# A change to a kernel

A Trainium2 kernel in Tile for eight cores. Each change is traced through the code before it is run; then its result is given, and at the end why.

## The inputs

From the reference program:

~~~python
D_MODEL = 1024
BATCH = 1
SEQ = 1024
DEPTH = 1
DEC_BATCH = 1
DEC_SEQ = 1024
PAST_LEN = 128
HEAD_DIM = 64
N_HEADS_A = D_MODEL // (2 * HEAD_DIM)
N_HEADS_B = D_MODEL // (2 * HEAD_DIM)
N_KV_B = N_HEADS_B // 4
WIDTH_A = N_HEADS_A * HEAD_DIM
WIDTH_B = N_HEADS_B * HEAD_DIM
MIX_WIDTH = WIDTH_A + WIDTH_B
KV_WIDTH_B = N_KV_B * HEAD_DIM
IN_COLS = 3 * WIDTH_A + WIDTH_B + 2 * KV_WIDTH_B
IN_SPLITS = (WIDTH_A, 2 * WIDTH_A, 3 * WIDTH_A, 3 * WIDTH_A + WIDTH_B, 3 * WIDTH_A + WIDTH_B + KV_WIDTH_B)
DILATED_PATTERNS = ((128, 1), (512, 4), (2048, 16))
N_MEM = 256
N_HEADS_MEM = 4
HEAD_DIM_MEM = D_MODEL // N_HEADS_MEM
D_FF = 2816
CONV_W = 3
GRID_W = 64
ROPE_THETA = 10000.0
Q_BLOCK = 128
LN_EPS = 1e-5
RMS_EPS = 1e-6
kernel_name = 'hybrid_dilated_axial_gqa_encoder'
_first_inputs = setup_float32
_narrow_inputs = setup_float32
~~~

The reference program's inputs, by name, type and shape, before any split over the cores:

~~~text
x_prompt: bfloat16 [1, 1024, 1024]
x_sample: bfloat16 [1, 1024, 1024]
mem_prompt: bfloat16 [1, 256, 1024]
mem_sample: bfloat16 [1, 256, 1024]
w_in: bfloat16 [1, 1024, 2304]
q_norm_g: bfloat16 [1, 64]
k_norm_g: bfloat16 [1, 64]
out_norm_a: bfloat16 [1, 512]
out_norm_b: bfloat16 [1, 512]
w_o: bfloat16 [1, 1024, 1024]
ln1_g: bfloat16 [1, 1024]
ln1_b: bfloat16 [1, 1024]
wc_q: bfloat16 [1, 1024, 1024]
wc_k: bfloat16 [1, 1024, 1024]
wc_v: bfloat16 [1, 1024, 1024]
wc_o: bfloat16 [1, 1024, 1024]
ln2_g: bfloat16 [1, 1024]
ln2_b: bfloat16 [1, 1024]
w_up: bfloat16 [1, 1024, 5632]
conv_w: bfloat16 [1, 3, 2816]
conv_b: bfloat16 [1, 2816]
w_down: bfloat16 [1, 2816, 1024]
ln3_g: bfloat16 [1, 1024]
ln3_b: bfloat16 [1, 1024]
~~~

## The kernel

This version passes the check below. Parts that the changes do not touch are left out, as marked.

~~~python
import math
import ml_dtypes
import numpy as np
import concourse.bass as bass
from concourse import mybir
F32 = mybir.dt.float32
BF = mybir.dt.bfloat16
F16 = mybir.dt.float16
ACT = mybir.ActivationFunctionType
ALU = mybir.AluOpType
AX = mybir.AxisListType
GROUP = [list(range(8))]
CORES = ("core_a", "core_b", "hbm")
NEG = -1.0e30
ALPHA = 2.0 ** 0.25
NFF = 22
def input_shard_spec():
    row = (None, CORES, None)
    col = (None, None, CORES)
    return {"wc_k": col, "wc_v": col, "x_prompt": row, "x_sample": row, "mem_prompt": row, "mem_sample": row}
def _rope(pos, dim):
    inv = 10000.0 ** (-np.arange(0, dim, 2, dtype=np.float64) / dim)
    ang = pos[:, None] * inv[None, :]
    return np.cos(ang), np.sin(ang)
# ... lines 25 to 31 left out
    cc, sc = _rope(t % 64, 32)
    cb = np.concatenate([cr, cr, cc, cc], 1)
    sb = np.concatenate([sr, -sr, sc, -sc], 1)
    def lay(m):
        return np.ascontiguousarray(m.reshape(8, 128, 64).transpose(1, 0, 2))
    tac, tas = lay(ca).astype(bf), lay(sa).astype(bf)
    tbc, tbs = lay(cb).astype(np.float32), lay(sb).astype(np.float32)
    p = np.arange(128)[:, None]
    x = np.arange(256)[None, :]
    def band(d):
        return np.where(np.abs(d) <= 64, 0.0, NEG)
# ... lines 43 to 57 left out
    masks = np.concatenate([ms, mt4, m23], 1).astype(bf)
    return dict(tac=tac, tas=tas, tbc=tbc, tbs=tbs, masks=masks,
                sel=sel.astype(bf), idb=np.eye(128).astype(bf), idh=np.eye(128).astype(np.float16))
def inst(i):
    return getattr(i, "ins", i)
class K:
    def __init__(self, tc, ins, outs):
        self.tc, self.nc, self.ins, self.outs = tc, tc.nc, ins, outs
        self.flip = 0
    def load(self, out, in_):
        return self.nc.sync.dma_start(out=out, in_=in_)
    def evac(self, out, in_, eng=None):
        if eng is None:
            self.flip += 1
            eng = "v" if self.flip % 2 else "s"
        if eng == "v":
            self.nc.vector.tensor_copy(out, in_)
        else:
            self.nc.scalar.copy(out, in_)
    def s2(self):
        return self.pw.tile([128, 1024], F32, name="s2", tag="S2", bufs=2)
    def p1(self, shape, dtype=F32):
        return self.ps.tile(shape, dtype, name="p1", tag="P1", bufs=1)
    def a1(self, shape, dtype=F32):
        return self.ps.tile(shape, dtype, name="a1", tag="A1", bufs=3)
    def consts(self):
        nc, ins = self.nc, self.ins
        tb = _tables()
        cp = self.cp
        self.idb = cp.tile([128, 128], BF, name="idb")
        self.idh = cp.tile([128, 128], F16, name="idh")
        self.load(self.idb[:], nc.inline_tensor(tb["idb"], "c_idb")[:, :])
        self.tb = tb
    def att_consts(self):
        nc, tb, ap = self.nc, self.tb, self.ap
        ins = self.ins
        self.tac = ap.tile([128, 8, 64], BF, name="tac")
        self.tas = ap.tile([128, 8, 64], BF, name="tas")
        cb = ap.tile([128, 8, 64], F32, name="cb", tag="P12", bufs=2)
        sb = ap.tile([128, 8, 64], F32, name="sb", tag="P12", bufs=2)
        self.load(cb[:], nc.inline_tensor(tb["tbc"], "c_tbc")[:, :, :])
        self.load(sb[:], nc.inline_tensor(tb["tbs"], "c_tbs")[:, :, :])
        gb = ap.tile([128, 128], BF, name="gb")
        self.load(gb[:, 0:64], ins["q_norm_g"][0].partition_broadcast(128))
        self.load(gb[:, 64:128], ins["k_norm_g"][0].partition_broadcast(128))
        self.tbc = ap.tile([128, 8, 128], F32, name="tbc")
        self.tbs = ap.tile([128, 8, 128], F32, name="tbs")
        for t, base in ((self.tbc, cb), (self.tbs, sb)):
            for z in range(2):
                c = slice(64 * z, 64 * z + 64)
                nc.vector.scalar_tensor_tensor(t[:, :, c], base[:], (1.0, 8.0)[z], gb[:, c].unsqueeze(1).to_broadcast([128, 8, 64]),
                                               op0=ALU.mult, op1=ALU.mult)
        self.load(self.tac[:], nc.inline_tensor(tb["tac"], "c_tac")[:, :, :])
        self.load(self.tas[:], nc.inline_tensor(tb["tas"], "c_tas")[:, :, :])
        self.load(self.idh[:], nc.inline_tensor(tb["idh"], "c_idh")[:, :])
        self.masks = ap.tile([128, 7, 256], BF, name="masks")
        self.load(self.masks[:], nc.inline_tensor(tb["masks"], "c_masks")[:, :, :])
        self.sel = ap.tile([128, 4, 4, 128], BF, name="sel")
        self.load(self.sel[:], nc.inline_tensor(tb["sel"], "c_sel")[:, :, :, :])
        self.nhalf = self.cp.tile([128, 16], F32, name="nhalf")
        nc.vector.memset(self.nhalf[:], -0.5)
    def load_win(self):
        nc, ins = self.nc, self.ins
        pid = nc.sync.partition_id()
        w = ins["w_in"][0].rearrange("(k p) n -> p k n", p=128)
        self.win = self.ap.tile([128, 8, 384], BF, name="win")
        grp = pid // 4
        offs = [pid * 64, 512 + pid * 64, 1024 + pid * 64, 2176 + grp * 64, 1536 + pid * 64, 2048 + grp * 64]
        for j, o in enumerate(offs):
            self.load(self.win[:, :, 64 * j:64 * j + 64], w[:, :, bass.ds(o, 64)])
    def own_x(self):
        nc, ins, cp = self.nc, self.ins, self.cp
        self.xown = []
        for n in ("x_prompt", "x_sample"):
            xo = cp.tile([128, 1024], BF, name="xown", tag="xo", bufs=2)
            self.load(xo[:], ins[n][0])
            self.xown.append(xo)
    def own_mem(self):
        self.mo = []
        for n in ("mem_prompt", "mem_sample"):
            mo = self.wp.tile([32, 1024], BF, name="mo", tag="x1", bufs=2)
            self.load(mo[:], self.ins[n][0])
            self.mo.append(mo)
    def gather(self, dst, src):
        with self.tc.collective(replica_groups=GROUP, shared_outs=[dst], sems=1) as cc:
            (r,) = cc.sems
            inc = cc.remote_dma_broadcast_einops(dst, src, remote_sem=r, repeat="R p f -> S p R f")
            cc.wait_inc(r, inc, acquire=[dst])
    def transpose_x(self, b):
        nc = self.nc
        xT = self.cp.tile([128, 8, 1024], BF, name="xT", tag="kva" if b == 0 else "wco", bufs=1)
        ps = self.a1([128, 8, 128], BF)
        for k in range(8):
            nc.tensor.transpose(ps[:, k, :], self.xown[b][:, 128 * k:128 * k + 128], self.idb[:])
        own = self.wp.tile([128, 1024], BF, name="xTo", tag="tT", bufs=3)
        self.evac(own[:], ps[:].rearrange("p k t -> p (k t)"), "v")
        self.gather(xT[:], own[:])
        return xT
    def transpose_mem(self):
        nc = self.nc
        ps = self.a1([128, 8, 2, 32], BF)
        for b in range(2):
            for k in range(8):
                nc.tensor.transpose(ps[:, k, b, :], self.mo[b][:, 128 * k:128 * k + 128], self.idb[0:32, 0:32])
        own = self.wp.tile([128, 512], BF, name="mTo", tag="tT", bufs=3)
        self.evac(own[:], ps[:].rearrange("p k b t -> p (k b t)"), "v")
        self.memT = self.cp.tile([128, 8, 512], BF, name="memT", tag="wq", bufs=1)
        self.gather(self.memT[:], own[:])
    def proj_tiles(self, b):
        nc, ap = self.nc, self.ap
        pa = ap.tile([128, 8, 257], BF, name="pa", tag="pa", bufs=2)
        nc.gpsimd.memset(pa[:, :, 256:257], 1.0)
        qkA = ap.tile([128, 8, 128], BF, name="qkA", tag="qkA", bufs=2)
        qkB = ap.tile([128, 8, 128], F16, name="qkB", tag="qkB", bufs=2)
        self.pj.append((pa, qkA, qkB, {}))
    def proj_mm(self, b, i, n):
        nc = self.nc
        pa, _, _, qkfs = self.pj[b]
        h, o = i // 4, i % 4
        if o == 0:
            qkfs[h] = self.ap.tile([128, 4, 128], F32, name="qkf", tag="qkf", bufs=2)
        qkf = qkfs[h]
        p3 = self.s2()[:].rearrange("p (j n) -> p j n", j=2) if n == 2 else self.a1([128, 1, 384])[:]
        for j in range(n):
            for k in range(8):
                nc.tensor.matmul(p3[:, j, 0:384], lhsT=self.xT[b][:, i + j, 128 * k:128 * k + 128],
                                 rhs=self.win[:, k, :], start=(k == 0), stop=(k == 7))
        nc.scalar.copy(qkf[:, o:o + n, :], p3[:, :, 256:384])
        nc.scalar.copy(pa[:, i:i + n, 0:256], p3[:, :, 0:256])
    def rope(self, b, h):
        nc, ap = self.nc, self.ap
        pa, qkA, qkB, qkfs = self.pj[b]
        qkf = qkfs[h]
        i4 = slice(4 * h, 4 * h + 4)
        sq = ap.tile([128, 4, 128], F32, name="sq", tag="sq", bufs=1)
        nc.scalar.activation(sq[:], qkf[:], ACT.Square)
        u = ap.tile([128, 4, 128], F32, name="u", tag="u", bufs=1)
        w = ap.tile([128, 4, 128], F32, name="w", tag="w", bufs=1)
        nc.vector.tensor_tensor(u[:], qkf[:], self.tbc[:, i4, :], op=ALU.mult)
        ss = ap.tile([128, 8], F32, name="ss", tag="ss", bufs=2)
        nc.vector.tensor_reduce(ss[:], sq[:].rearrange("p i (n e) -> p (i n) e", n=2), axis=AX.X, op=ALU.add)
        rs = ap.tile([128, 8], F32, name="rs", tag="rs", bufs=2)
        nc.vector.tensor_scalar(ss[:], ss[:], 64.0e-6, None, op0=ALU.add)
        nc.gpsimd.tensor_tensor(rs[:], ss[:], self.nhalf[:, 0:8], op=ALU.pow)
        nc.vector.tensor_tensor(w[:], qkf[:], self.tbs[:, i4, :], op=ALU.mult)
        v = lambda t: t[:].rearrange("p i (m h e) -> p (i m) h e", m=4, h=2)
        nc.vector.tensor_tensor(v(u)[:, :, 0, :], v(u)[:, :, 0, :], v(w)[:, :, 1, :], op=ALU.add)
        nc.vector.tensor_tensor(v(u)[:, :, 1, :], v(u)[:, :, 1, :], v(w)[:, :, 0, :], op=ALU.add)
        nc.vector.tensor_tensor(qkB[:, i4, :].rearrange("p i (n e) -> p (i n) e", n=2),
                                u[:].rearrange("p i (n e) -> p (i n) e", n=2),
                                rs[:].unsqueeze(2).to_broadcast([128, 8, 64]), op=ALU.mult)
    def rope_a(self, b, h):
        nc, ap = self.nc, self.ap
        pa, qkA, _, _ = self.pj[b]
        i4 = slice(4 * h, 4 * h + 4)
        ua = ap.tile([128, 4, 128], BF, name="ua", tag="ua", bufs=1)
        wa = ap.tile([128, 4, 128], BF, name="wa", tag="wa", bufs=1)
        qk4 = lambda t: t.rearrange("p i (n e) -> p i n e", n=2)
        for o, tb in ((ua, self.tac), (wa, self.tas)):
            nc.vector.tensor_tensor(qk4(o[:]), qk4(pa[:, i4, 0:128]), tb[:, i4, :].unsqueeze(2).to_broadcast([128, 4, 2, 64]), op=ALU.mult)
        va = lambda t: t.rearrange("p i (n h e) -> p (i n) h e", n=2, h=2)
        o = va(qkA[:, i4, :])
        nc.vector.tensor_tensor(o[:, :, 0, :], va(ua[:])[:, :, 0, :], va(wa[:])[:, :, 1, :], op=ALU.add)
        nc.vector.tensor_tensor(o[:, :, 1, :], va(ua[:])[:, :, 1, :], va(wa[:])[:, :, 0, :], op=ALU.add)
    def qk_trans(self, b, h):
        nc = self.nc
        _, qkA, qkB, _ = self.pj[b]
        qTB, kTB, qTA, kTA = self.qk[b]
        for src_, ident, dt, qT, kT in ((qkB, self.idh, F16, qTB, kTB), (qkA, self.idb, BF, qTA, kTA)):
            ps = self.a1([128, 4, 128], dt)
            for t in range(4):
                nc.tensor.transpose(ps[:, t, :], src_[:, 4 * h + t, :], ident[:])
            pf = ps[:].rearrange("p i t -> p (i t)")
            nc.scalar.mul(qT[0:64, 512 * h:512 * h + 512], pf[0:64, :], 1.0 if dt == F16 else 0.125)
            nc.vector.tensor_copy(kT[0:64, 512 * h:512 * h + 512], pf[64:128, :])
            if h == 0 and dt == BF:
                nc.vector.tensor_copy(kT[0:64, 1024:1088], pf[64:128, 0:64])
    def qk_tiles(self):
        nc, ap = self.nc, self.ap
        self.qk = []
        for b in range(2):
            st = []
            for dt, wrap in ((F16, 0), (BF, 64)):
                qT = ap.tile([128, 1024], dt, name="qT", tag="qT%d" % wrap, bufs=2)
                kT = ap.tile([128, 1024 + wrap], dt, name="kT", tag="kT%d" % wrap, bufs=2)
                nc.gpsimd.memset(qT[64:128, :], 0.0)
                nc.gpsimd.memset(kT[64:128, :], 0.0)
                nc.gpsimd.memset(kT[64:65, :], 1.0)
                st += [qT, kT]
            self.qk.append(st)
    def neg_half(self, dst, neg, ident, h, strided=False):
        nc = self.nc
        ps = self.a1([65, 512])
        for a in range(4):
            if strided:
                o, n = ps[64:65, a:512:4], 2 * a + h
            else:
                o, n = ps[64:65, 128 * a:128 * a + 128], 4 * h + a
            nc.tensor.matmul(o, lhsT=neg[:, n:n + 1], rhs=ident[:], start=True, stop=True)
        nc.scalar.copy(dst[64:65, 512 * h:512 * h + 512], ps[64:65, :])
    def b_max(self, b, h, a):
        nc, ap = self.nc, self.ap
        qT, kT = self.qk[b][0:2]
        st = self.at[b]
        if a == 0:
            st["m"] = ap.tile([128, 4], F32, name="mB", tag="mB", bufs=2)
            if h == 0:
                st["neg"] = ap.tile([128, 8], F16, name="negB", tag="negB", bufs=2)
        m = st["m"]
        i = 4 * h + a
        ps = self.s2()
        for z in range(2):
            nc.tensor.matmul(ps[:, 512 * z:512 * z + 512], lhsT=qT[:, 128 * i:128 * i + 128],
                             rhs=kT[:, 512 * z:512 * z + 512], start=True, stop=True)
        if a % 2 == 1:
            sc = ap.tile([128, 1024], BF, name="sc", tag="sc", bufs=2)
            nc.scalar.copy(sc[:], ps[:])
            nc.vector.tensor_scalar(sc[:], sc[:], NEG, None, op0=ALU.max, op1=ALU.max, accum_out=m[:, a:a + 1])
        else:
            nc.vector.tensor_reduce(m[:, a:a + 1], ps[:], axis=AX.X, op=ALU.max)
        if a == 3:
            nc.vector.tensor_scalar(st["neg"][:, 4 * h:4 * h + 4], m[:], -1.0, None, op0=ALU.mult)
    def b_neg(self, b, h):
        self.neg_half(self.qk[b][0], self.at[b]["neg"], self.idh, h)
    def b_exp(self, b, h, j):
        nc = self.nc
        qT, kT = self.qk[b][0:2]
        if h == 0 and j == 0:
            self.PB[b] = self.cp.tile([128, 8, 1024], BF, name="PB", tag=("wo", "wco")[b], bufs=1)
        ps = self.s2()
        for z in range(2):
            i = 2 * j + z
            nc.tensor.matmul(ps[:, 512 * z:512 * z + 512], lhsT=kT[:, 128 * i:128 * i + 128],
                             rhs=qT[:, 512 * h:512 * h + 512], start=True, stop=True)
        nc.scalar.activation(self.PB[b][:, 2 * j:2 * j + 2, 512 * h:512 * h + 512], ps[:].rearrange("p (z n) -> p z n", z=2), ACT.Exp)
    def b_pv(self, b, h):
# ... lines 294 to 296 left out
        for a in range(4):
            i = 4 * h + a
            for j in range(8):
                nc.tensor.matmul(o[:, a, :], lhsT=self.PB[b][:, j, 128 * i:128 * i + 128],
                                 rhs=pa[:, j, 192:257], start=(j == 0), stop=(j == 7))
        rd = ap.tile([128, 4], F32, name="rdB", tag="rdB", bufs=2)
        nc.vector.reciprocal(rd[:], o[:, :, 64])
        nc.vector.tensor_tensor(osend[:, 4 * h:4 * h + 4, 64:128], o[:, :, 0:64],
                                rd[:].unsqueeze(2).to_broadcast([128, 4, 64]), op=ALU.mult)
    def a_max(self, b, g):
        nc, ap = self.nc, self.ap
        qT, kT = self.qk[b][2:4]
        st = self.at[b]
        if g == 0:
            st["mA"] = ap.tile([128, 16], F32, name="mA", tag="mA", bufs=2)
        m = st["mA"]
        junk = ap.tile([128, 256], BF, name="junk", tag="junk", bufs=2)
        ps = self.a1([128, 2, 256])
        masks = []
        for j in range(2):
            s = 2 * (g % 4) + j
            if g < 4:
                w0 = min(max(128 * s - 64, 0), 768)
                lhsT, rhs = qT[:, 128 * s:128 * s + 128], kT[:, w0:w0 + 256]
                mask = self.masks[:, 0 if s == 0 else 2 if s == 7 else 1, :]
            else:
                r, h = s // 2, s % 2
                lhsT, rhs = qT[:, 512 * h + r:512 * h + 512:4], kT[:, r:1024:4]
                mask = self.masks[:, 5 + h, :]
            nc.tensor.matmul(ps[:, j, :], lhsT=lhsT, rhs=rhs, start=True, stop=True)
            masks.append(mask)
        for j in range(2):
            nc.vector.tensor_tensor_reduce(junk[:], ps[:, j, :], masks[j], 1.0, NEG, ALU.add, ALU.max,
                                           m[:, 2 * g + j:2 * g + j + 1])
        if g == 7:
            st["negA"] = neg = ap.tile([128, 16], BF, name="negA", tag="negA", bufs=2)
            nc.vector.tensor_scalar(neg[:], m[:], -1.0, None, op0=ALU.mult)
            st["qT2"] = qT2 = self.wp.tile([128, 1024], BF, name="qT2", tag="x1", bufs=2)
            nc.vector.tensor_copy(qT2[:], qT[:])
    def a_neg(self, b, i):
        st = self.at[b]
        if i < 2:
            self.neg_half(st["qT2"], st["negA"][:, 8:16], self.idb, i, True)
        else:
            self.neg_half(self.qk[b][2], st["negA"][:, 0:8], self.idb, i - 2)
    def a_exp(self, b, g):
        nc, ap, idb, mk = self.nc, self.ap, self.idb, self.masks
        qT, kT = self.qk[b][2:4]
        st = self.at[b]
        if g == 4:
            st["P12"] = ap.tile([128, 16, 256], BF, name="P12", tag="P12", bufs=2)
        qT2 = st["qT2"]
        ps = self.a1([128, 2, 256])
        for j in range(2):
            s = 2 * (g % 4) + j
            if g >= 4:
                r, c = s // 2, s % 2
                parts = [(slice(0, 256), kT[:, 512 * c + r:512 * c + 512:4], qT2[:, r:1024:4], 5 + c)]
            elif s == 0:
                parts = [(slice(0, 128), kT[:, 960:1088], qT[:, 896:1024], 3),
                         (slice(128, 256), kT[:, 960:1088], qT[:, 0:128], 3)]
            else:
                parts = [(slice(0, 256), kT[:, 128 * s - 64:128 * s + 64], qT[:, 128 * s - 128:128 * s + 128], 4)]
            for c_, lhsT, rhs, mi in parts:
                nc.tensor.matmul(ps[:, j, c_], lhsT=idb[:], rhs=mk[:, mi, c_], start=True, stop=False)
                nc.tensor.matmul(ps[:, j, c_], lhsT=lhsT, rhs=rhs, start=False, stop=True)
        nc.scalar.activation(st["P12"][:, 2 * g:2 * g + 2, :], ps[:], ACT.Exp)
    def a_values(self, b):
        nc, ap, idb = self.nc, self.ap, self.idb
        pa = self.pj[b][0]
        ps = self.a1([128, 8, 64])
        nc.tensor.matmul(ps[0:64, 0, :], lhsT=idb[:, 64:128], rhs=pa[:, 7, 128:192], start=True, stop=True)
        nc.tensor.matmul(ps[0:64, 1:8, :], lhsT=idb[:, 64:128], rhs=pa[:, 0:7, 128:192], start=True, stop=True)
        nc.tensor.matmul(ps[64:128, :, :], lhsT=idb[:, 0:64], rhs=pa[:, :, 128:192], start=True, stop=True)
        vsh = ap.tile([128, 8, 65], BF, name="vsh", tag="vsh", bufs=2)
        nc.gpsimd.memset(vsh[:, :, 64:65], 1.0)
        self.evac(vsh[:, :, 0:64], ps[:], "s")
        ps = self.a1([128, 8, 64])
        for r in range(4):
            for a in range(4):
                nc.tensor.matmul(ps[32 * a:32 * a + 32, 2 * r:2 * r + 2, :], lhsT=idb[:, r::4],
                                 rhs=pa[:, a::4, 128:192], start=True, stop=True, tile_position=(0, 32 * a))
        vcl = ap.tile([128, 8, 65], BF, name="vcl", tag="vcl", bufs=2)
        nc.gpsimd.memset(vcl[:, :, 64:65], 1.0)
        self.evac(vcl[:, :, 0:64], ps[:], "s")
        self.at[b]["vsh"], self.at[b]["vcl"] = vsh, vcl
    def a_class(self, b, q):
        nc, ap = self.nc, self.ap
        st = self.at[b]
        if q == 0:
            st["oc"] = ap.tile([128, 8, 66], BF, name="oc", tag="oc", bufs=2)
            nc.gpsimd.tensor_copy(st["oc"][:, :, 65], st["negA"][:, 8:16])
        oc, P2, vcl = st["oc"], st["P12"][:, 8:16, :], st["vcl"]
        o = self.a1([128, 4, 65])
        for j in range(4):
            n = 4 * q + j
            r, h = n // 2, n % 2
            for c in range(2):
                nc.tensor.matmul(o[:, j, :], lhsT=P2[:, 2 * r + c, 128 * h:128 * h + 128],
                                 rhs=vcl[:, 2 * r + c, :], start=(c == 0), stop=(c == 1))
        self.evac(oc[:, 4 * q:4 * q + 4, 0:65], o[:], "s")
    def a_final(self, b, h):
        nc, ap = self.nc, self.ap
        st, osend = self.at[b], self.osend[b]
        P1, oc, neg, vsh = st["P12"][:, 0:8, :], st["oc"], st["negA"], st["vsh"]
        if 1:
            on = self.a1([128, 4, 66])
            for a in range(4):
                for r in range(4):
                    nc.tensor.matmul(on[:, a, :], lhsT=self.sel[:, r, a, :], rhs=oc[:, 2 * r + h, :],
                                     start=(r == 0), stop=(r == 3))
            o = self.a1([128, 4, 65])
            for a in range(4):
                i = 4 * h + a
                nc.tensor.matmul(o[:, a, :], lhsT=P1[:, i, 128:256], rhs=vsh[:, i, :], start=True, stop=False)
                s = (i + 1) % 8
                nc.tensor.matmul(o[:, a, :], lhsT=P1[:, s, 0:128], rhs=vsh[:, s, :], start=False, stop=True)
            mn = ap.tile([128, 4], F32, name="mn", tag="mn", bufs=2)
            d = ap.tile([128, 2, 4], F32, name="d", tag="d", bufs=2)
            n1 = neg[:, 4 * h:4 * h + 4]
            nc.vector.tensor_tensor(mn[:], n1, on[:, :, 65], op=ALU.min)
            nc.vector.tensor_tensor(d[:, 0], mn[:], n1, op=ALU.subtract)
            nc.vector.tensor_tensor(d[:, 1], mn[:], on[:, :, 65], op=ALU.subtract)
            wt = ap.tile([128, 2, 4], F32, name="wt", tag="wt", bufs=2)
            nc.scalar.activation(wt[:], d[:], ACT.Exp)
            t1 = ap.tile([128, 2, 4, 65], F32, name="t1", tag="t1", bufs=1)
            nc.vector.tensor_tensor(t1[:, 1], on[:, :, 0:65], wt[:, 1].unsqueeze(2).to_broadcast([128, 4, 65]), op=ALU.mult)
            nc.vector.tensor_tensor(t1[:, 0], o[:], wt[:, 0].unsqueeze(2).to_broadcast([128, 4, 65]), op=ALU.mult)
            nc.vector.tensor_tensor(t1[:, 0], t1[:, 0], t1[:, 1], op=ALU.add)
            rd = ap.tile([128, 4], F32, name="rdA", tag="rdA", bufs=2)
            nc.vector.reciprocal(rd[:], t1[:, 0, :, 64])
            nc.vector.tensor_tensor(osend[:, 4 * h:4 * h + 4, 0:64], t1[:, 0, :, 0:64],
                                    rd[:].unsqueeze(2).to_broadcast([128, 4, 64]), op=ALU.mult)
    def exchange(self, osend, mix):
        with self.tc.collective(replica_groups=GROUP, shared_outs=[mix[:]], sems=1) as cc:
            (r,) = cc.sems
            inc = cc.remote_dma_broadcast_einops(mix[:], osend[:], remote_sem=r, rearrange="R p S f -> S p R f")
            cc.wait_inc(r, inc, acquire=[mix[:]])
    def mem_load(self):
        ins = self.ins
        self.wkv = self.wp.tile([128, 2, 8, 128], BF, name="wkv", tag="z", bufs=1)
        self.load(self.wkv[:, 0], ins["wc_k"][0].rearrange("(k p) n -> p k n", p=128))
        self.load(self.wkv[:, 1], ins["wc_v"][0].rearrange("(k p) n -> p k n", p=128))
    def mem_kv(self, step):
        nc = self.nc
        memT = self.memT[:].rearrange("p r (k b t) -> p k b r t", k=8, b=2)
        if step == 0:
            self.kva = self.cp.tile([128, 8, 1024], BF, name="kva", tag="kva", bufs=1)
            self.kv = self.wp.tile([128, 1024], BF, name="kv", tag="nat", bufs=3)
            self.vt = self.wp.tile([128, 512], BF, name="vt", tag="nat", bufs=3)
        kv, vt = self.kv, self.vt
        if step < 2:
            o = (kv[:, 0:512], vt[:])[step]
            for b in range(2):
                ps = self.a1([128, 8, 32])
                for k in range(8):
                    nc.tensor.matmul(ps[:], lhsT=self.wkv[:, step, k, :], rhs=memT[:, k, b], start=(k == 0), stop=(k == 7))
                self.evac(o[:, 256 * b:256 * b + 256], ps[:].rearrange("p r t -> p (r t)"), "s")
        elif step == 2:
            ps = self.a1([128, 512], BF)
            for i in range(4):
                nc.tensor.transpose(ps[:, 128 * i:128 * i + 128], vt[:, 128 * i:128 * i + 128], self.idb[:])
            self.evac(kv[:, 512:1024], ps[:], "s")
        else:
            self.gather(self.kva[:], kv[:])
    def transpose8(self, src, dst):
        ps = self.a1([128, 8, 128], BF)
        for k in range(8):
            self.nc.tensor.transpose(ps[:, k, :], src[:, 128 * k:128 * k + 128], self.idb[:])
        self.evac(dst, ps[:], "v")
    def norm_half(self, st, h, x, ps):
        nc, wp = self.nc, self.wp
        if h == 0:
            st["z"] = wp.tile([128, 1024], F32, name="z", tag="z", bufs=1)
            st["bn"] = wp.tile([128, 2, 6], F32, name="st", tag="st", bufs=2)
        hs = slice(512 * h, 512 * h + 512)
        nc.vector.scalar_tensor_tensor(st["z"][:, hs], x[:, hs], ALPHA, ps, op0=ALU.mult, op1=ALU.add)
        nc.vector.bn_stats(st["bn"][:, h, :], st["z"][:, hs])
    def norm_rest(self, st, g, bb, out, done=None):
        nc, wp, z = self.nc, self.wp, st["z"]
        mv = wp.tile([128, 2], F32, name="mv", tag="mv", bufs=2)
        nc.vector.bn_aggr(mv[:], st["bn"][:].rearrange("p a b -> p (a b)"))
        rs = wp.tile([128, 1], F32, name="rsl", tag="rsl", bufs=2)
        nc.vector.tensor_scalar(rs[:], mv[:, 1:2], 1e-5, None, op0=ALU.add)
        nc.gpsimd.tensor_tensor(rs[:], rs[:], self.nhalf[:, 0:1], op=ALU.pow)
        n = wp.tile([128, 1024], BF, name="n", tag="nat", bufs=3)
# ... lines 483 to 489 left out
    def row_half(self, aT, w, h):
        ps = self.a1([128, 512])
        for k in range(8):
            self.nc.tensor.matmul(ps[:], lhsT=aT[:, k, :], rhs=w[:, k, 512 * h:512 * h + 512], start=(k == 0), stop=(k == 7))
        return ps[:]
    def tT(self, name):
        return self.wp.tile([128, 8, 128], BF, name=name, tag="tT", bufs=3)
    def nat(self, name, shape=(128, 1024)):
        return self.wp.tile(list(shape), BF, name=name, tag="nat", bufs=3)
    def p_rms(self, b):
        nc, wp, mix, st = self.nc, self.wp, self.mixes[b], self.po[b]
        ss = wp.tile([128, 2], F32, name="ssp", tag="ssp", bufs=2)
        rs = wp.tile([128, 2], F32, name="rsp", tag="rsp", bufs=2)
        jk = self.nat("jk", (128, 8, 64))
        for t in range(2):
            i = nc.scalar.activation(jk[:], mix[:, :, 64 * t:64 * t + 64], ACT.Square, accum_out=ss[:, t:t + 1])
        self.chain = [i] * 3
        nc.vector.tensor_scalar(ss[:], ss[:], 1.0 / 512, 1e-6, op0=ALU.mult, op1=ALU.add)
        nc.gpsimd.tensor_tensor(rs[:], ss[:], self.nhalf[:, 0:2], op=ALU.pow)
        st["rs"] = rs
    def p_scale(self, b):
        nc, mix, st = self.nc, self.mixes[b], self.po[b]
        st["mn"] = mn = self.nat("mn_")
        for t in range(2):
            nc.vector.scalar_tensor_tensor(mn[:, 512 * t:512 * t + 512].rearrange("p (r e) -> p r e", r=8),
                                           mix[:, :, 64 * t:64 * t + 64], st["rs"][:, t:t + 1],
                                           self.gab[:, 512 * t:512 * t + 512].rearrange("p (r e) -> p r e", r=8),
                                           op0=ALU.mult, op1=ALU.mult)
    def p_trans(self, b, src, name):
        st = self.po[b]
        st[name] = self.tT(name)
        self.transpose8(st[src], st[name][:])
    def p_wo(self, b, h):
        st = self.po[b]
        self.norm_half(st, h, self.xown[b], self.row_half(st["mT"], self.wo, h))
    def p_ln1(self, b):
        st = self.po[b]
        st["x1"] = self.wp.tile([128, 1024], BF, name="x1", tag="x1", bufs=2)
        self.norm_rest(st, self.ln["ln1_g"], self.ln["ln1_b"], st["x1"])
    def p_wq(self, b, u):
        nc, st = self.nc, self.po[b]
        if u == 0:
            st["qT"] = self.tT("cqT")
        ps = self.a1([128, 4, 128])
        for j in range(4):
            e = 4 * u + j
            for k in range(8):
                nc.tensor.matmul(ps[:, j, :], lhsT=self.wq[:, k, 128 * e:128 * e + 128], rhs=st["x1T"][:, k, :],
                                 start=(k == 0), stop=(k == 7))
        self.evac(st["qT"][:, 4 * u:4 * u + 4, :], ps[:], "s")
    def p_s(self, b, u):
        nc, wp, st, kva = self.nc, self.wp, self.po[b], self.kva
        if u == 0:
            st["m"] = wp.tile([128, 4], F32, name="mC", tag="mC", bufs=2)
            st["den"] = wp.tile([128, 4], F32, name="denC", tag="denC", bufs=2)
            st["P"] = self.nat("PC", (128, 4, 256))
        m, den, P, qT = st["m"], st["den"], st["P"], st["qT"]
        ps = self.a1([128, 2, 256])
        for j in range(2):
            h = 2 * u + j
            for z in range(2):
                nc.tensor.matmul(ps[:, j, :], lhsT=qT[:, 2 * h + z, :], rhs=kva[:, 2 * h + z, 256 * b:256 * b + 256],
                                 start=(z == 0), stop=(z == 1))
        nc.vector.tensor_reduce(m[:, 2 * u:2 * u + 2], ps[:], axis=AX.X, op=ALU.max)
        nc.vector.tensor_scalar(m[:, 2 * u:2 * u + 2], m[:, 2 * u:2 * u + 2], -1.0 / 16, None, op0=ALU.mult)
        for j in range(2):
            h = 2 * u + j
            nc.scalar.activation(P[:, h, :], ps[:, j, :], ACT.Exp, bias=m[:, h:h + 1], scale=1.0 / 16,
                                 accum_out=den[:, h:h + 1])
    def p_pn(self, b):
        nc, st = self.nc, self.po[b]
        nc.vector.reciprocal(st["den"][:], st["den"][:])
        Pn = self.nat("PnC", (128, 4, 256))
        for h in range(4):
            nc.vector.tensor_scalar(Pn[:, h, :], st["P"][:, h, :], st["den"][:, h:h + 1], None, op0=ALU.mult)
        st["Pn"] = Pn[:].rearrange("p h m -> p (h m)")
        self.p_trans(b, "Pn", "PT")
    def p_pv(self, b, u):
        nc, st, kva = self.nc, self.po[b], self.kva
        if u == 0:
            st["oT"] = self.tT("coT")
        ps = self.a1([128, 4, 128])
        for j in range(4):
            e = 4 * u + j
            for mt in range(2):
                c = 512 + 128 * (2 * b + mt)
                nc.tensor.matmul(ps[:, j, :], lhsT=kva[:, e, c:c + 128], rhs=st["PT"][:, 2 * (e // 2) + mt, :],
                                 start=(mt == 0), stop=(mt == 1))
        self.evac(st["oT"][:, 4 * u:4 * u + 4, :], ps[:], "s")
    def p_wco(self, b, h):
        st = self.po[b]
        self.norm_half(st, h, st["x1"], self.row_half(st["oT"], self.wco, h))
    def p_ln2(self, b):
        st = self.po[b]
        st["x2"] = self.cp.tile([128, 1024], BF, name="x2", tag="xo", bufs=2)
        self.norm_rest(st, self.ln["ln2_g"], self.ln["ln2_b"], st["x2"])
    def p_halo(self, b):
        nc, wp, st = self.nc, self.wp, self.po[b]
        x2T = st["x2T"] = wp.tile([128, 8, 130], BF, name="x2T", tag="mix", bufs=2)
        self.transpose8(st["x2"], x2T[:, :, 1:129])
        he = wp.tile([128, 16], BF, name="he", tag="he", bufs=2)
        nc.vector.tensor_copy(he[:].rearrange("p (k s) -> p k s", s=2), x2T[:, :, 1:129:127])
        hb = self.hb[b]
        with self.tc.collective(replica_groups=GROUP, shared_outs=[hb[:]], sems=1) as cc:
            (r,) = cc.sems
            inc = cc.remote_dma_broadcast_einops(hb[:, 1:9, :], he[:], remote_sem=r, repeat="R p f -> S p R f")
            cc.wait_inc(r, inc, acquire=[hb[:]])
    def p_edges(self, b):
        nc, x2T, pid = self.nc, self.po[b]["x2T"], self.vpid
        h4 = self.hb[b][:].rearrange("p s (k c) -> p s k c", c=2)
        nc.vector.tensor_copy(x2T[:, :, 0:1], h4[:, bass.ds(pid, 1), :, 1:2].rearrange("p s k c -> p (s k) c"))
        nc.vector.tensor_copy(x2T[:, :, 129:130], h4[:, bass.ds(pid + 2, 1), :, 0:1].rearrange("p s k c -> p (s k) c"))
    def load_wup(self):
        ins, fp = self.ins, self.fp
        wu = ins["w_up"][0].rearrange("(k p) n -> p k n", p=128)
        self.wup = []
        for f0 in range(0, NFF, 3):
            n = 128 * min(3, NFF - f0)
            w = fp.tile([128, 8, 2, n], BF, name="wup%d" % f0)
            for z in range(2):
                for k in (0, 4):
                    self.load_after(w[:, k:k + 4, z, :], wu[:, k:k + 4, 2816 * z + 128 * f0:2816 * z + 128 * f0 + n])
            self.wup.append(w)
    def load_after(self, out, in_):
        i = self.load(out, in_)
        q = self.chain
        sync = mybir.DependencyInfo(mybir.DependencyClass.Sync, mybir.DependencyReason.DATA)
        self.tc.add_manual_dep(inst(i), inst(q[-3]).name, sync, reason="load order")
        q.append(i)
    def f_mm(self, b, f0):
        nc, st = self.nc, self.po[b]
        x2T, w = st["x2T"], self.wup[f0 // 3]
        if f0 == 0:
            st["hT"] = self.fp.tile([128, NFF, 128], BF, name="hT", tag="hT", bufs=2)
        nf = min(3, NFF - f0)
        gp = self.pw.tile([128, 3, 130], F32, name="gp", tag="G", bufs=2)
        vp = self.pw.tile([128, 3, 128], F32, name="vp", tag="V", bufs=2)
        for o, z, xs in ((gp, 0, slice(0, 130)), (vp, 1, slice(1, 129))):
            for j in range(nf):
                for k in range(8):
                    nc.tensor.matmul(o[:, j, :], lhsT=w[:, k, z, 128 * j:128 * j + 128], rhs=x2T[:, k, xs],
                                     start=(k == 0), stop=(k == 7))
        st["f", f0] = gp, vp
    def f_conv(self, b, f0):
        nc, st = self.nc, self.po[b]
        gp, vp = st["f", f0]
        cg = self.fp.tile([128, 3, 128], F32, name="cg", tag="cg", bufs=2)
        fs = [(j, lambda i, f=f0 + j: self.cw[:, 22 * i + f:22 * i + f + 1]) for j in range(min(3, NFF - f0))]
        for j, cw in fs:
            nc.scalar.activation(cg[:, j, :], gp[:, j, 1:129], ACT.Identity, bias=cw(3), scale=cw(1))
        for i in (0, 2):
            for j, cw in fs:
                nc.vector.scalar_tensor_tensor(cg[:, j, :], gp[:, j, i:i + 128], cw(i), cg[:, j, :], op0=ALU.mult, op1=ALU.add)
        st["f", f0] = cg, vp
    def f_act(self, b, f0):
        nc, st = self.nc, self.po[b]
        cg, vp = st["f", f0]
        nf = min(3, NFF - f0)
        ge = self.fp.tile([128, 3, 128], BF, name="ge", tag="ge", bufs=1)
        nc.scalar.activation(ge[:, 0:nf, :], cg[:, 0:nf, :], ACT.Gelu)
        nc.vector.tensor_tensor(st["hT"][:, f0:f0 + nf, :], ge[:, 0:nf, :], vp[:, 0:nf, :], op=ALU.mult)
    def down(self, b, n):
        st = self.po[b]
        ps = self.p1([128, 512]) if n == 0 else self.a1([128, 512])
        for f in range(NFF):
            self.nc.tensor.matmul(ps[:], lhsT=st["hT"][:, f, :], rhs=self.wdn(f)[:, 512 * n:512 * n + 512],
                                  start=(f == 0), stop=(f == NFF - 1))
        self.norm_half(st, n, st["x2"], ps[:])
    def finish(self, b):
        nc, wp, st = self.nc, self.wp, self.po[b]
        y = wp.tile([128, 1024], BF, name="y", tag="nat", bufs=3)
        out = self.outs[b][0].rearrange("(i p) d -> p i d", p=128)
        def send(h, hs):
            ya = self.fp.tile([128, 8, 512], BF, name="ya", tag="wup%d" % (3 * (2 * b + h)), bufs=1)[:]
            with self.tc.collective(replica_groups=GROUP, shared_outs=[ya], sems=1) as cc:
                (r,) = cc.sems
                inc = cc.remote_dma_broadcast_einops(ya, y[:, hs], remote_sem=r, repeat="R p f -> S p R f")
                cc.wait_inc(r, inc, acquire=[ya])
            self.load(out[:, :, hs], ya)
        self.norm_rest(st, self.ln["ln3_g"], self.ln["ln3_b"], y, send)
    def attention(self):
        wp = self.wp
        c = lambda f, *a: (lambda: f(*a))
        run = lambda items: [f() for f in items]
        def weave(*lists):
            n = max(len(l) for l in lists)
            out = []
            for i in range(n):
                for l in lists:
                    lo, hi = len(l) * i // n, len(l) * (i + 1) // n
                    out += l[lo:hi]
            return out
        def head(b):
            m = [c(self.b_max, b, 0, a) for a in range(4)]
            am = [c(self.a_max, b, g) for g in range(2)]
            return [c(self.a_values, b)] + m + am + [c(self.b_neg, b, 0)]
        def mid(b):
            out = []
            for i in range(4):
                out += [c(self.a_max, b, 2 + i), c(self.b_exp, b, 0, i), c(self.b_max, b, 1, i)]
            return out + [c(self.a_max, b, 6), c(self.a_max, b, 7), c(self.b_neg, b, 1)]
        def tail(b):
            out = []
            for i in range(4):
                out += [c(self.b_exp, b, 1, i), c(self.a_neg, b, i)]
            out += [c(self.a_exp, b, 4), c(self.a_exp, b, 5), c(self.b_pv, b, 0), c(self.a_exp, b, 6), c(self.a_exp, b, 7),
                    c(self.a_exp, b, 0), c(self.b_pv, b, 1), c(self.a_class, b, 0), c(self.a_exp, b, 1), c(self.a_class, b, 1),
                    c(self.a_exp, b, 2), c(self.a_exp, b, 3), c(self.a_final, b, 0), c(self.a_final, b, 1), c(self.send, b)]
            return out
        run([c(self.proj_mm, 0, 0, 2), c(self.proj_mm, 0, 2, 2), c(self.rope, 0, 0), c(self.rope_a, 0, 0), c(self.proj_mm, 0, 4, 2),
             c(self.proj_mm, 0, 6, 2), c(self.rope, 0, 1), c(self.rope_a, 0, 1), c(self.proj_mm, 1, 0, 2), c(self.qk_trans, 0, 0),
             c(self.proj_mm, 1, 2, 2), c(self.rope, 1, 0), c(self.proj_mm, 1, 4, 2), c(self.qk_trans, 0, 1), c(self.a_values, 0),
             c(self.rope_a, 1, 0), c(self.proj_mm, 1, 6, 2)])
        run(head(0)[1:])
        late = [self.conv_consts, c(self.rope, 1, 1), c(self.rope_a, 1, 1), c(self.qk_trans, 1, 0), c(self.qk_trans, 1, 1)]
        mem = [c(self.mem_kv, i) for i in range(4)]
        run(weave(mid(0), late[:2]) + late[2:])
        run(weave(tail(0) + [c(self.load_w, "wo")], head(1) + mem + [c(self.load_w, "wq")]))
        m1 = mid(1)
        run(m1[:6])
        t1 = tail(1)
        run(weave(m1[6:] + t1[:-3], self.steps("0rms 0sc 0tm 0wo0 0wo1 0ln1")))
        run(t1[-3:-2] + self.steps("0tx") + t1[-2:])
        self.load_w("wco")
    def steps(self, text):
        return [(lambda t=t: self.step(t)) for t in text.split()]
    def step(self, t):
        b, n = int(t[0]), t[1:]
        table = dict(rms=self.p_rms, sc=self.p_scale, ln1=self.p_ln1, pn=self.p_pn, ln2=self.p_ln2, halo=self.p_halo,
                     edge=self.p_edges, fin=self.finish)
        if n in table:
            return table[n](b)
        if n in ("tm", "tx"):
            return self.p_trans(b, *(("mn", "mT") if n == "tm" else ("x1", "x1T")))
        u = int(n[-1])
        if n[0] == "F":
            self.f_mm(b, 3 * u)
            if u:
                self.f_act(b, 3 * u - 3)
            self.f_conv(b, 3 * u)
            if u == 7:
                self.f_act(b, 3 * u)
            return
        dict(wo=self.p_wo, wq=self.p_wq, s=self.p_s, pv=self.p_pv, wco=self.p_wco, d=self.down)[n[:-1]](b, u)
    def rest(self):
        run = lambda t: [g() for g in self.steps(t)]
        run("0wq0 1rms")
        self.load_wup()
        run("0wq1 1sc 0s0 0s1 1tm 0pn 1wo0 0pv0 1wo1 0pv1 1ln1 0wco0 0wco1 1tx 0ln2 1wq0 1wq1 0halo 1s0 1s1 0edge "
            "0F0 1pn 0F1 1pv0 1pv1 1wco0 1wco1 0F2 1ln2 0F3 0F4 1halo 0F5 0F6 1edge 0F7")
        self.load_wdown()
        run("1F0 1F1 1F2 1F3 1F4 1F5 1F6 1F7 0d0 0d1 0fin 1d0 1d1 1fin")
    def send(self, b):
        mix = self.wp.tile([128, 8, 128], BF, name="mix", tag="mix", bufs=2)
        self.exchange(self.osend[b], mix)
        self.mixes.append(mix)
    def build(self):
        tc, nc, ins = self.tc, self.nc, self.ins
        self.mixes, self.po = [], [{}, {}]
        with tc.sbuf_pool(name="cp", bufs=1) as cp, tc.sbuf_pool(name="wp", bufs=1) as wp, \
# ... lines 750 to 753 left out
            for b in range(2):
                hb = cp.tile([128, 10, 16], BF, name="hb%d" % b)
                nc.gpsimd.memset(hb[:], 0.0)
                self.hb.append(hb)
            self.vpid = nc.vector.partition_id()
            with tc.sbuf_pool(name="ap", bufs=1) as ap, tc.psum_pool(name="pw", bufs=1) as pw:
# ... lines 760 to 773 left out
                self.osend = [ap.tile([128, 8, 128], BF, name="osend", tag="osend", bufs=2) for b in range(2)]
                self.load_late(("gab",))
                self.cwn_load()
                E = mybir.EngineType
# ... lines 778 to 784 left out
    def load_wdown(self):
# ... lines 786 to 788 left out
        for tag, f0, nf in (("wo", 6, 8), ("wq", 14, 8), ("wco", 0, 6)):
            w = cp.tile([128, 8, 1024], BF, name="wd_" + tag, tag=tag, bufs=1)
# ... lines 791 to 794 left out
        for n, tg in (("ln3_g", "ln1_g"), ("ln3_b", "ln1_b")):
            t = cp.tile([128, 1024], BF, name=n, tag=tg, bufs=1)
            self.load(t[:], ins[n][0].partition_broadcast(128))
            self.ln[n] = t
        self.wdn = lambda f: parts[f]
    def load_w(self, a):
        n = {"wo": "w_o", "wq": "wc_q", "wco": "wc_o"}[a]
        w = self.cp.tile([128, 8, 1024], BF, name=a, tag=a, bufs=1)
        src = self.ins[n][0].rearrange("(k p) n -> p k n", p=128)
        for k in range(0, 8, 2):
            self.load(w[:, k:k + 2, :], src[:, k:k + 2, :])
        setattr(self, a, w)
    def load_late(self, names):
        nc, cp, ins = self.nc, self.cp, self.ins
        if "gab" not in names:
            return
        self.mem_load()
        self.gab = cp.tile([128, 1024], BF, name="gab")
# ... lines 813 to 815 left out
        for n in ("ln1_g", "ln1_b", "ln2_g", "ln2_b"):
            t = cp.tile([128, 1024], BF, name=n, tag=n, bufs=1)
            self.load(t[:], ins[n][0].partition_broadcast(128))
            self.ln[n] = t
    def conv_consts(self):
        nc, cp, cwn = self.nc, self.cp, self.cwn
        ps = self.a1([128, 88], BF)
        nc.tensor.transpose(ps[:], cwn[:], self.idb[0:88, 0:88])
        self.cw = cp.tile([128, 88], F32, name="cw")
        nc.vector.tensor_copy(self.cw[:], ps[:])
    def cwn_load(self):
        cp, ins = self.cp, self.ins
        self.cwn = cwn = cp.tile([88, 128], BF, name="cwn")
        self.load(cwn[0:66, :], ins["conv_w"][0].rearrange("w (f p) -> (w f) p", p=128))
        self.load(cwn[66:88, :], ins["conv_b"][0].rearrange("(f p) -> f p", p=128))
def kernel(tc, ins, outs):
    K(tc, ins, outs).build()
~~~

## The check

Each version is built for the chip and then run in the instruction-level simulator with its race detector on. The run must end, and the outputs must be finite and agree with the reference within bounds. A version can fail by a data race, a semaphore race, a deadlock, NaN or inf, wrong values, a read of memory that it has not written, or a refusal by the build. The simulator fills memory that was never written with NaN and refuses most reads of bytes that still belong to an earlier tile. Tile gives a tile its slot at its first write; tiles of one tag take their slots in the order in which the code first writes them, while other ready work may be reordered; a deadlock over slots is found when the kernel is built.

## Change 1, to the kernel above

~~~diff
--- before.py
+++ after.py
@@ -199,7 +199,7 @@
         rs = ap.tile([128, 8], F32, name="rs", tag="rs", bufs=2)
         nc.vector.tensor_scalar(ss[:], ss[:], 64.0e-6, None, op0=ALU.add)
         nc.gpsimd.tensor_tensor(rs[:], ss[:], self.nhalf[:, 0:8], op=ALU.pow)
-        nc.vector.tensor_tensor(w[:], qkf[:], self.tbs[:, i4, :], op=ALU.mult)
+        nc.gpsimd.tensor_tensor(w[:], qkf[:], self.tbs[:, i4, :], op=ALU.mult)
         v = lambda t: t[:].rearrange("p i (m h e) -> p (i m) h e", m=4, h=2)
         nc.vector.tensor_tensor(v(u)[:, :, 0, :], v(u)[:, :, 0, :], v(w)[:, :, 1, :], op=ALU.add)
         nc.vector.tensor_tensor(v(u)[:, :, 1, :], v(u)[:, :, 1, :], v(w)[:, :, 0, :], op=ALU.add)
@@ -259,11 +259,8 @@
         nc, ap = self.nc, self.ap
         qT, kT = self.qk[b][0:2]
         st = self.at[b]
-        if a == 0:
-            st["m"] = ap.tile([128, 4], F32, name="mB", tag="mB", bufs=2)
-            if h == 0:
-                st["neg"] = ap.tile([128, 8], F16, name="negB", tag="negB", bufs=2)
-        m = st["m"]
+        if a == 0 and h == 0:
+            st["neg"] = ap.tile([128, 8], F16, name="negB", tag="negB", bufs=2)
         i = 4 * h + a
         ps = self.s2()
         for z in range(2):
@@ -272,11 +269,9 @@
         if a % 2 == 1:
             sc = ap.tile([128, 1024], BF, name="sc", tag="sc", bufs=2)
             nc.scalar.copy(sc[:], ps[:])
-            nc.vector.tensor_scalar(sc[:], sc[:], NEG, None, op0=ALU.max, op1=ALU.max, accum_out=m[:, a:a + 1])
+            nc.vector.tensor_scalar(sc[:], sc[:], -1.0, None, op0=ALU.mult, op1=ALU.min, accum_out=st["neg"][:, i:i + 1])
         else:
-            nc.vector.tensor_reduce(m[:, a:a + 1], ps[:], axis=AX.X, op=ALU.max)
-        if a == 3:
-            nc.vector.tensor_scalar(st["neg"][:, 4 * h:4 * h + 4], m[:], -1.0, None, op0=ALU.mult)
+            nc.vector.tensor_reduce(st["neg"][:, i:i + 1], ps[:], axis=AX.X, op=ALU.max, negate=True)
     def b_neg(self, b, h):
         self.neg_half(self.qk[b][0], self.at[b]["neg"], self.idh, h)
     def b_exp(self, b, h, j):
@@ -308,11 +303,11 @@
         qT, kT = self.qk[b][2:4]
         st = self.at[b]
         if g == 0:
-            st["mA"] = ap.tile([128, 16], F32, name="mA", tag="mA", bufs=2)
-        m = st["mA"]
-        junk = ap.tile([128, 256], BF, name="junk", tag="junk", bufs=2)
+            st["negA"] = ap.tile([128, 16], BF, name="negA", tag="negA", bufs=2)
+        if g == 4:
+            st["qT2"] = qT2 = self.wp.tile([128, 1024], BF, name="qT2", tag="x1", bufs=2)
+            nc.gpsimd.tensor_copy(qT2[:], qT[:])
         ps = self.a1([128, 2, 256])
-        masks = []
         for j in range(2):
             s = 2 * (g % 4) + j
             if g < 4:
@@ -323,16 +318,9 @@
                 r, h = s // 2, s % 2
                 lhsT, rhs = qT[:, 512 * h + r:512 * h + 512:4], kT[:, r:1024:4]
                 mask = self.masks[:, 5 + h, :]
-            nc.tensor.matmul(ps[:, j, :], lhsT=lhsT, rhs=rhs, start=True, stop=True)
-            masks.append(mask)
-        for j in range(2):
-            nc.vector.tensor_tensor_reduce(junk[:], ps[:, j, :], masks[j], 1.0, NEG, ALU.add, ALU.max,
-                                           m[:, 2 * g + j:2 * g + j + 1])
-        if g == 7:
-            st["negA"] = neg = ap.tile([128, 16], BF, name="negA", tag="negA", bufs=2)
-            nc.vector.tensor_scalar(neg[:], m[:], -1.0, None, op0=ALU.mult)
-            st["qT2"] = qT2 = self.wp.tile([128, 1024], BF, name="qT2", tag="x1", bufs=2)
-            nc.vector.tensor_copy(qT2[:], qT[:])
+            nc.tensor.matmul(ps[:, j, :], lhsT=self.idb[:], rhs=mask, start=True, stop=False)
+            nc.tensor.matmul(ps[:, j, :], lhsT=lhsT, rhs=rhs, start=False, stop=True)
+        nc.vector.tensor_reduce(st["negA"][:, 2 * g:2 * g + 2], ps[:], axis=AX.X, op=ALU.max, negate=True)
     def a_neg(self, b, i):
         st = self.at[b]
         if i < 2:
@@ -679,37 +667,31 @@
                     lo, hi = len(l) * i // n, len(l) * (i + 1) // n
                     out += l[lo:hi]
             return out
-        def head(b):
-            m = [c(self.b_max, b, 0, a) for a in range(4)]
-            am = [c(self.a_max, b, g) for g in range(2)]
-            return [c(self.a_values, b)] + m + am + [c(self.b_neg, b, 0)]
-        def mid(b):
-            out = []
-            for i in range(4):
-                out += [c(self.a_max, b, 2 + i), c(self.b_exp, b, 0, i), c(self.b_max, b, 1, i)]
-            return out + [c(self.a_max, b, 6), c(self.a_max, b, 7), c(self.b_neg, b, 1)]
-        def tail(b):
-            out = []
-            for i in range(4):
-                out += [c(self.b_exp, b, 1, i), c(self.a_neg, b, i)]
-            out += [c(self.a_exp, b, 4), c(self.a_exp, b, 5), c(self.b_pv, b, 0), c(self.a_exp, b, 6), c(self.a_exp, b, 7),
-                    c(self.a_exp, b, 0), c(self.b_pv, b, 1), c(self.a_class, b, 0), c(self.a_exp, b, 1), c(self.a_class, b, 1),
-                    c(self.a_exp, b, 2), c(self.a_exp, b, 3), c(self.a_final, b, 0), c(self.a_final, b, 1), c(self.send, b)]
-            return out
-        run([c(self.proj_mm, 0, 0, 2), c(self.proj_mm, 0, 2, 2), c(self.rope, 0, 0), c(self.rope_a, 0, 0), c(self.proj_mm, 0, 4, 2),
-             c(self.proj_mm, 0, 6, 2), c(self.rope, 0, 1), c(self.rope_a, 0, 1), c(self.proj_mm, 1, 0, 2), c(self.qk_trans, 0, 0),
-             c(self.proj_mm, 1, 2, 2), c(self.rope, 1, 0), c(self.proj_mm, 1, 4, 2), c(self.qk_trans, 0, 1), c(self.a_values, 0),
-             c(self.rope_a, 1, 0), c(self.proj_mm, 1, 6, 2)])
-        run(head(0)[1:])
-        late = [self.conv_consts, c(self.rope, 1, 1), c(self.rope_a, 1, 1), c(self.qk_trans, 1, 0), c(self.qk_trans, 1, 1)]
+        rope = lambda b, h: [c(self.rope, b, h), c(self.rope_a, b, h)]
+        trans = lambda b: [c(self.qk_trans, b, h) for h in range(2)]
+        bmax = lambda b, h: [c(self.b_max, b, h, a) for a in range(4)]
+        bexp = lambda b, h: [c(self.b_exp, b, h, a) for a in range(4)]
+        amax = lambda b, *gs: [c(self.a_max, b, g) for g in gs]
+        aneg = lambda b: [c(self.a_neg, b, i) for i in range(4)]
+        aexp = lambda b: [c(self.a_exp, b, g) for g in (4, 5, 6, 7, 0, 1, 2, 3)]
+        cls = lambda b: [c(self.a_class, b, q) for q in range(2)]
+        fin = lambda b: [c(self.a_final, b, q) for q in range(2)]
+        neg = lambda b, h: [c(self.b_neg, b, h)]
+        pv = lambda b, h: [c(self.b_pv, b, h)]
         mem = [c(self.mem_kv, i) for i in range(4)]
-        run(weave(mid(0), late[:2]) + late[2:])
-        run(weave(tail(0) + [c(self.load_w, "wo")], head(1) + mem + [c(self.load_w, "wq")]))
-        m1 = mid(1)
-        run(m1[:6])
-        t1 = tail(1)
-        run(weave(m1[6:] + t1[:-3], self.steps("0rms 0sc 0tm 0wo0 0wo1 0ln1")))
-        run(t1[-3:-2] + self.steps("0tx") + t1[-2:])
+        run([c(self.proj_mm, 0, 0, 2), c(self.proj_mm, 0, 2, 2)] + rope(0, 0) + [c(self.proj_mm, 0, 4, 2), c(self.proj_mm, 0, 6, 2)]
+            + rope(0, 1) + [c(self.proj_mm, 1, 0, 2), c(self.qk_trans, 0, 0), c(self.proj_mm, 1, 2, 2), c(self.a_values, 0)]
+            + amax(0, 0) + [c(self.proj_mm, 1, 4, 2), c(self.qk_trans, 0, 1)] + bmax(0, 0)[:1] + amax(0, 1)
+            + [c(self.proj_mm, 1, 6, 2), self.conv_consts] + bmax(0, 0)[1:] + neg(0, 0))
+        run(weave(bmax(0, 1), bexp(0, 0), amax(0, 4, 5, 6, 7, 2, 3), rope(1, 0)) + neg(0, 1))
+        run(weave(bexp(0, 1), aneg(0) + aexp(0), rope(1, 1) + trans(1) + bmax(1, 0)[:1] + amax(1, 0), pv(0, 0)))
+        run(weave(bmax(1, 0)[1:] + neg(1, 0), cls(0) + pv(0, 1) + fin(0) + [c(self.send, 0)],
+                  [c(self.a_values, 1)] + amax(1, 4, 5, 6, 7, 1, 2, 3), mem))
+        self.load_w("wo")
+        self.load_w("wq")
+        run(weave(bmax(1, 1) + neg(1, 1), bexp(1, 0), aneg(1) + aexp(1)))
+        post = self.steps("0rms 0sc 0tm 0wo0 0wo1 0ln1 0tx")
+        run(weave(bexp(1, 1) + pv(1, 0) + pv(1, 1), cls(1) + fin(1), post) + [c(self.send, 1)])
         self.load_w("wco")
     def steps(self, text):
         return [(lambda t=t: self.step(t)) for t in text.split()]
~~~

### Trace

1. The diff, hunk by hunk.
 - `rope`: the `w` product moves from VectorE to GpSimd. Operands are `w`, `qkf` and `tbs`, all F32 in SBUF.
 - `b_max`: tile `mB` goes. Both branches write column `i` of `negB` (F16 [128, 8]), by `op1=ALU.min, accum_out` or by a reduce with `negate=True`.
 - `a_max`, start: `mA`, `junk` and the `masks` list go. `negA` (BF [128, 16]) is made at g == 0. `qT2` (tag `x1`, bufs 2) is copied on GpSimd at g == 4.
 - `a_max`, end: the mask enters PSUM by an `idb` matmul, and one reduce writes `negA[:, 2g:2g+2]`. The final negation block goes.
 - `attention`: the schedule is rebuilt from lists and five weaves. Tags touched through order: A1, S2, qkf, P12, x1, wo, wco, wq, kva, nat, mix, z.

2. `rope`: is the new GpSimd multiply legal? GpSimd cannot touch PSUM, but `qkf` is an `ap` tile, filled by `nc.scalar.copy(qkf[...], p3[...])`, and `tbs` and `w` are in SBUF. Its neighbour before it is the `pow` into `rs`, which waits for `ss` from VectorE; `ss` needs only `sq`. The VectorE adds wait for `w`. With bufs 1, the next `w` waits for the previous rope's adds, which wait only for that rope's own `u` and `w`. No cycle forms.

3. `b_max`: are all eight columns of `negB` written before use? For h = 0 they are i = 0..3, with a = 0, 2 by reduce and a = 1, 3 by accumulator. `neg_half` for h = 0 reads columns `4 * h + a` = 0..3, and h = 1 reads 4..7. The tile is made at `a == 0 and h == 0`, and `bmax(b, 0)[:1]` is the first call in both batches.

4. Is the value the same? The odd branch forms -s and takes the minimum, which is -max(s); the even branch negates a maximum. Were the accumulator to start from 0, the result would be min(0, -max), still a valid shift in `exp(s - m)` for scores that are not far below zero. The normalising column of `pa` cancels any shift. The old code also rounded to F16 before use.

5. Could the 16-bit destinations be refused? `accum_out=st["neg"][:, i:i + 1]` is F16, and the reduces write F16 and BF, where the passing code used F32 statistics. The operations are max and min, which select a value and build no running sum, so a rule about low-precision accumulation has little to protect here. The Trainium skill says the accumulator read rejects int32, and names no other dtype. It does not describe the builder's precision check or the `negate` argument, and whether lines 750 to 753 of `build` set a permission is left out. This stays a residual risk, not a finding.

6. `a_max` PSUM groups. `ps` is [128, 2, 256] F32 = 2048 bytes, one bank. For j = 0: mask with start, scores without; then j = 1 likewise. Could the j = 1 mask, ready early, run before the j = 0 scores? Its `start=True` clears the whole bank's bits, as the Trainium skill's PSUM page states, so the j = 0 scores would then overwrite the mask. Tile keeps two TensorE instructions on one bank of a tile in queue order, and the PSUM page says matmul writes land in issue order. Code order therefore holds: j = 0 is complete when j = 1 clears bits.

7. Mask layout: `idb` as lhsT gives out[q, k] = mask[q, k], the orientation formerly added to `ps[:, j, :]`. Products with the -1e30 entries are 0 × -1e30 or 1 × -1e30, finite in F32. A score added to -1e30 vanishes. The reduce takes [128, 2, 256] to [128, 2], columns 2g and 2g + 1, the same indexing as `mA`.

8. `qT2`: copied at g == 4 before `a_neg` writes row 64 of `qT`? All `amax(0, ...)` finish in the first weave or before it, and `aneg(0)` is in the second. For batch 1, `amax(1, 0)` is in weave two, the rest in weave three, `aneg(1)` in weave four. So `a_max` sees row 64 equal to the memset 0 everywhere. GpSimd reads BF in SBUF, which is legal.

9. `negA` creation: g = 0 comes first in both batches. The order is 0, 1, 4, 5, 6, 7, 2, 3 for batch 0 and 0, 4, 5, 6, 7, 1, 2, 3 for batch 1, so all sixteen columns are written before `aneg`.

10. Early reads in the first run. `amax(0, 0)` follows `qk_trans(0, 0)`: s = 1 has w0 = 64 and reads `kT[:, 64:320]`, inside 0:512. `amax(0, 1)`, s = 3, has w0 = 320 and reads up to 576, so it needs the second half; `qk_trans(0, 1)` precedes it. `bmax(0, 0)` reads keys up to 1024 and also follows it. `a_values(0)` follows all four projections of batch 0.

11. `qkf` slots: tiles are (0,0), (0,1), (1,0), (1,1) over 2 slots. `proj_mm(1, 4)` makes the fourth and needs the second released; its readers are in `rope(0, 1)`, already in code. The third is held until `rope(1, 0)` in weave one, and no fifth exists.

12. Row 64 of B: `bmax(0, 1)` in weave one reads query columns 512 on, while `neg(0, 0)` wrote 0..511; `neg(0, 1)` is appended after the weave. `bexp(0, 1)` is in weave two. For batch 1, `neg(1, 0)` ends its list in weave three, `bexp(1, 0)` is in weave four, `neg(1, 1)` there too, and `bexp(1, 1)` in weave five.

13. Does `pv(0, 0)` run too soon? Its one-element list has n = 12, so `(i + 1) // 12` turns 1 only at i = 11. It needs `bexp(0, 0)`, finished in weave one. `pv(0, 1)` is in weave three, after `bexp(0, 1)`. The unseen start of `b_pv` does not change these reads.

14. Weave three, n = 8: the six-item list lands at i = 1, 2, 3, 5, 6, 7, so `send(0)` is at i = 7; `mem` lands at 1, 3, 5, 7. `send(0)` then precedes `mem_kv(3)`. The order is alike on all cores, and neither reads data that the other writes.

15. Slots with large tags. `wo`: `PB[0]` last read in `pv(0, 1)`, then `load_w("wo")`. `wq`: `memT` read in weave three, then `load_w("wq")`. `wco`: `xT[1]`, then `PB[1]`, then the load at the end. `x1`: two `mo`, `qT2` of 0, `qT2` of 1, then `x1`, which waits for `aexp(0)`. `z`: `wkv` is read by mem steps 0 and 1, before `0wo0`. `nat`: `kv`, `vt`, `jk`, then `mn_` after the gather. `P12`: `cb`, `sb`, then one per batch. No waiter precedes its releaser in code.

16. Post steps: `0rms` needs `mixes[0]`, appended in weave three; `0wo0` needs `self.wo`, set before weave four. `conv_consts` is called once, after `cwn_load`, which `build` prints ahead of the elided lines; `cw` is used only in `f_conv`. `send(1)` closes after `pv(1, 1)` and `fin(1)`. SBUF shrinks by `mB`, `mA` and `junk`.

17. No failure follows from the printed lines. The riskiest new access is the two-matmul mask group sharing a bank; the j loop's order, with queue order on TensorE, closes it. The remaining doubt is a build refusal over the 16-bit reduction outputs. The forecast is a pass.

Verdict before the run: it passes the check (chance of passing: 72 in 100).

### Result

The version passed the check.

## Why change 1 passed

A near version read memory that it had not written, or went out of bounds:

~~~text
concourse.bass_interp.WorkerFailure: Worker process crashed during simulation: 2 (exit code 1), 3 (exit code 1)
Worker 2 raised RuntimeError: Attempt to read data for sbuf tensor qT_221 (id: 33) accessed memory that's partially uninitialized
(The other workers' errors are in this exception's `raised`, and on stderr.)
~~~

From that version to this one:

~~~diff
--- before.py
+++ after.py
@@ -305,4 +305,5 @@
         if g == 0:
             st["negA"] = ap.tile([128, 16], BF, name="negA", tag="negA", bufs=2)
+        if g == 4:
             st["qT2"] = qT2 = self.wp.tile([128, 1024], BF, name="qT2", tag="x1", bufs=2)
             nc.gpsimd.tensor_copy(qT2[:], qT[:])
~~~

The full-tile copy `nc.gpsimd.tensor_copy(qT2[:], qT[:])` could most easily have broken. `qk_trans` fills rows 0 to 63 of `qT` one half at a time, `512 * h:512 * h + 512`. `qk_tiles` memsets only rows 64 to 127.

The new first run places `amax(0, 0)` after `qk_trans(0, 0)` but before `qk_trans(0, 1)`. The scores of group 0 need only the first half. A copy of `qT[:]` at that point also reads columns 512 to 1023 of rows 0 to 63, which nothing has written.

`if g == 4:` prevents this. Batch 0 meets group 4 in the first weave, after `c(self.qk_trans, 0, 1)`, and before `aneg(0)` writes row 64.

The near version made the copy under `if g == 0:`, and its run stopped on "sbuf tensor qT_221", "partially uninitialized". The message names no instruction, but this copy is the only instruction that the two versions place differently, and its source is the `qT` of tag `qT64`; it must be batch 0's. Batch 1 is safe at either group, since `trans(1)` precedes `amax(1, 0)`.

The kernel before the change copied at `g == 7`, after both halves. The rule, no read of bytes never written, comes from the check and the message. On a chip the near version is not run.

The trace in hindsight. The forecast was right. Steps 8 and 10 together hold the reason: step 10 has `amax(0, 0)` follow `qk_trans(0, 0)` and read keys of the first half only, and step 8 puts the copy at g == 4. Neither joins them: step 8 tests the copy against row 64 only, never against the unwritten second half, and step 17 names the mask group as the riskiest access.

The pass settles step 5's doubt, that the build might refuse F16 and BF reduction outputs, and shows that the `negate` argument builds. Step 16 rested on unseen lines of `build` for when `attention` is called after `cwn_load`.

To carry over. When a schedule change moves one group of a step ahead of a producer that fills a tile half by half, check every read in that step, whole-tile copies included, against the halves written by then.
